# A change to a kernel

A Trainium2 kernel in raw Bass. Each change is traced through the code before it is run; then its result is given, and at the end why.

## The inputs

From the reference program:

~~~python
D_MODEL = 1024
BATCH = 1
SEQ = 1024
DEPTH = 1
DEC_BATCH = 8
DEC_SEQ = 16
PAST_LEN = 256
CHUNK = 64
MIX_WIDTH = D_MODEL
SSD_WIDTH = MIX_WIDTH // 2
SSD_HEAD_DIM = 64
SSD_HEADS = SSD_WIDTH // SSD_HEAD_DIM
SSD_GROUPS = 2
SSD_REP = SSD_HEADS // SSD_GROUPS
SSD_STATE = 128
SSD_CONV = 4
SSD_BLOCK = 64
SSD_XBC = SSD_WIDTH + 2 * SSD_GROUPS * SSD_STATE
SSD_NORM_GROUP = SSD_WIDTH // SSD_GROUPS
SSD_NORM_EPS = 1e-5
ATT_WIDTH = MIX_WIDTH - SSD_WIDTH
ATT_HEAD_DIM = 64
ATT_HEADS = ATT_WIDTH // (2 * ATT_HEAD_DIM)
ATT_V_DIM = 2 * ATT_HEAD_DIM
ATT_NORM_EPS = 1e-5
Q_BLOCK = 128
ROPE_THETA = 10000.0
MEM_LEN = 256
MEM_HEADS = 4
MEM_HEAD_DIM = D_MODEL // MEM_HEADS
FFN_HIDDEN = -(-8 * D_MODEL // (3 * 256)) * 256
NORM_EPS = 1e-6
IN_COLS = SSD_WIDTH + SSD_XBC + SSD_HEADS + 3 * ATT_WIDTH
kernel_name = 'hybrid_ssd_diffattn_stream_step'
~~~

The reference program's inputs, by name, type and shape:

~~~text
x_prompt: float32 [1, 1024, 1024]
x_sample: float32 [8, 16, 1024]
cache_attn_k: float32 [1, 8, 256, 4, 2, 64]
cache_attn_v: float32 [1, 8, 256, 4, 128]
state_ssm: float32 [1, 8, 8, 64, 128]
state_conv: float32 [1, 8, 3, 1024]
cache_mem_k: float32 [1, 8, 256, 4, 256]
cache_mem_v: float32 [1, 8, 256, 4, 256]
mem_prompt: float32 [1, 256, 1024]
w_in: float32 [1, 1024, 3080]
conv_w: float32 [1, 4, 1024]
conv_b: float32 [1, 1024]
dt_bias: float32 [1, 8]
a_log: float32 [1, 8]
d_skip: float32 [1, 8]
ssm_norm_w: float32 [1, 512]
lam_q1: float32 [1, 64]
lam_k1: float32 [1, 64]
lam_q2: float32 [1, 64]
lam_k2: float32 [1, 64]
subln_w: float32 [1, 128]
w_out: float32 [1, 1024, 1024]
g_mem: float32 [1, 1024]
wq_x: float32 [1, 1024, 1024]
wk_x: float32 [1, 1024, 1024]
wv_x: float32 [1, 1024, 1024]
wo_x: float32 [1, 1024, 1024]
g_pre_mix: float32 [1, 1024]
g_post_mix: float32 [1, 1024]
g_pre_x: float32 [1, 1024]
g_post_x: float32 [1, 1024]
g_pre_ffn: float32 [1, 1024]
g_post_ffn: float32 [1, 1024]
w_gate: float32 [1, 1024, 2816]
w_up: float32 [1, 1024, 2816]
w_down: float32 [1, 2816, 1024]
~~~

## The kernel

This version passes the check below. Parts that the changes do not touch are left out, as marked.

~~~python
from contextlib import ExitStack
import numpy as np
import concourse.bass as bass
from concourse import mybir
P = 128
D = 1024
KT = D // P
SEQ, DB, DS, PAST, MEM = 1024, 8, 16, 256, 256
NS = DB * DS
NTOK = SEQ + NS
NT = NTOK // P
NC = 384
CH = NTOK // NC
FT = 2816 // P
NG = FT // 2
H, DH = 4, 128
SH, SP_ = 8, 64
# ... lines 18 to 26 left out
I_TM, I_XB, I_WO, I_WQ, I_WX, I_FF = 0, 32, 40, 48, 56, 64
N_ITEMS = I_FF + 6 * NG
# ... lines 29 to 37 left out
R_DTB, R_ALOG, R_DSK, R_LAM = 0, 8, 16, 24
R_END = 280
def build(nc, xT, memT, wall, wdt, consts, vecs, rows, kc, vc, h0, sconv, cmk, cmv,
          y_o, k_o, v_o, ssm_o, conv_o, mk_o, mv_o, zs_d, q_d, h_d):
    with ExitStack() as ctx:
        def sb(name, shape, dt=F32):
            return ctx.enter_context(nc.sbuf_tensor(name, shape, dt))
        def sem(name):
            return ctx.enter_context(nc.semaphore(name))
# ... lines 47 to 83 left out
        T.update(overlay([("NL", [P, KT, NTOK], F32R)],
                         [("NLf", [P, KT, NTOK], F32)],
                         [("yA2", [P, 2, 512], F32), ("E", [P, SH, P], F32), ("MT", [P, SH, P], F32),
# ... lines 87 to 107 left out
        T.update(overlay([("sq0", [P, 2, NC], F32), ("sq1", [P, 2, NC], F32), ("rstd", [P, NC], F32),
# ... lines 109 to 113 left out
                         [("xs", [P, 512], F32), ("xdt", [P, 512], F32), ("ST", [P, 512], F32), ("zt", [P, 512], F32),
                          ("xdd", [P, 512], F32),
                          ("sm", [P, 128], F32), ("yoT", [P, 512], F32)],
# ... lines 117 to 122 left out
        dt_t = sb("dt_t", [P, NT, SH])
        ad_t = sb("ad_t", [P, NT, SH])
        row = sb("row", [P, R_END])
# ... lines 126 to 128 left out
        TT = nc.vector.tensor_tensor
# ... lines 130 to 132 left out
        act_f = nc.scalar.activation
        mm = nc.tensor.matmul
        ident = cst[:, C_ID:C_ID + P]
        ld = {n: sem("ld_" + n) for n in ("cst", "vec", "row", "mem", "x0", "x1", "x2", "wdt", "scv", "h0", "Hb0", "xr")}
        w_raw = [sem(f"w_raw_in{i}") for i in range(2)]
        w_hi = sem("w_hi_done")
        w_ready = sem("w_ready")
        w_used = sem("w_used")
        setup = sem("setup_done")
        n_sq, n_pc, n_std, n_t, n_hi, n_lo, n_res = (sem("norm_" + x) for x in
                                                     ("squares", "pieces", "std", "scaled", "high", "ready", "residual"))
        p_sq, p_add, p_sum, p_std, p_t = (sem("post_" + x) for x in ("squares", "added", "sums", "std", "scaled"))
        lin_mm, lin_ev = sem("lin_mm"), sem("lin_evac")
        xb_mm, xb_ev = sem("xbc_mm"), sem("xbc_evac")
        tm_mm, tm_ev = sem("tm_mm"), sem("tm_evac")
        st_out = [sem(f"stage_out{i}") for i in range(4)]
        mem_mm, mem_ev, mem_out = sem("mem_mm"), sem("mem_evac"), sem("mem_out")
        dve_c, act_c = sem("dve_chain"), sem("act_chain")
        out_s = sem("out_stores")
# ... lines 152 to 208 left out
            if z:
                pe.wait_ge(p_std, z)
            mm(B[6][:, 0:NC], ones[:, :], g("sqa")[:, z % CH, :], start=True, stop=True).then_inc(p_sum, 1)
        def post_added(z):
            return 24 * (z // CH) + 12 + 4 * (z % CH) + 4
        def post_std(act, z):
            act.wait_ge(p_sum, z + 1)
            if z:
                act.wait_ge(p_t, z)
            act_f(g("rstdp")[:], B[6][:, 0:NC], ACT.Sqrt, bias=eps6[:, :], scale=1.0 / D).then_inc(p_std, 1)
        def post_dve(dve, z, src, res):
            dve.wait_ge(p_std, z + 1)
            dlink(dve, nc.vector.reciprocal(g("rstdp")[:], g("rstdp")[:]))
            TT(src, src, g("rstdp")[:].unsqueeze(1).broadcast_to([P, KT, NC]), ALU.mult).then_inc(p_t, 1)
            dve.wait_ge(p_t, z + 1)
            TT(res, res, src, ALU.add).then_inc(n_res, 1)
        def cs(c):
            return slice(NC * c, NC * c + NC)
        def lin_unit(pe, base, turn, q, xh, xl):
            blk, c, s = q // 12, q % 12 // 4, q % 4
            if c == 0:
                pe.wait_ge(w_ready, base + 4 * blk + s + 1)
            pe.wait_ge(lin_ev, 24 * turn + q + 1)
            three(B[q % 4][:, 0:NC],
                  [(whi[s][:, P * k:P * k + P], wlo[s][:, P * k:P * k + P], xh[:, k, cs(c)], xl[:, k, cs(c)])
                   for k in range(KT)],
                  release=((0,) if (c == 0 and s == 0) or (c == CH - 1 and s) else ())).then_inc(lin_mm, 1)
        def lin_dst(dst, q):
            blk, c, s = q // 12, q % 12 // 4, q % 4
            return dst[:, 4 * blk + s, cs(c)]
        def lin_copy(act, turn, q, dst):
            act.wait_ge(lin_mm, 24 * turn + q + 1)
            act_f(lin_dst(dst, q), B[q % 4][:, 0:NC], ACT.Copy).then_inc(lin_ev, 1)
        def lin_post(act, turn, pair, q, dst, gain):
            act.wait_ge(lin_mm, 24 * turn + q + 1)
            n = 24 * pair + q
            if n:
                act.wait_ge(p_add, n)
            act_f(g("sqt")[:], B[q % 4][:, 0:NC], ACT.Square).then_inc(p_sq, 1)
            m = 4 * (q // 12) + q % 4
            act_f(lin_dst(dst, q), B[q % 4][:, 0:NC], ACT.Copy, scale=vec[:, gain + m:gain + m + 1]).then_inc(lin_ev, 1)
        def post_add(dve, pair, q):
            dve.wait_ge(p_sq, 24 * pair + q + 1)
            a = g("sqa")[:, q % 12 // 4, :]
            if q < 12 and q % 4 == 0:
                CP(a, g("sqt")[:]).then_inc(p_add, 1)
            else:
                dve.wait_ge(p_add, 24 * pair + q)
                TT(a, a, g("sqt")[:], ALU.add).then_inc(p_add, 1)
        def yA(t):
            return g("yA2")[:, t % 2, :]
        def tok(t):
            return slice(P * t, P * t + P)
        def bc(ap, shape):
            return ap.broadcast_to(shape)
        def tm_no(kind, jj, t):
            return 18 * kind + 9 * jj + t
        s_dt, s_dtm, s_dtc, s_dtu = sem("dt_ready"), sem("dt_mm"), sem("dt_copies"), sem("dt_act")
# ... lines 267 to 272 stand in the diff
                               "ydiag", "states", "state", "yraw", "yrms", "ynorm", "ytrans", "yout"))
        ld_z = sem("ld_z")
        s_yo1, s_yo2, s_xb8, s_nb = sem("ssd_yoff_t"), sem("ssd_yoff_copy"), sem("ssd_xddb"), sem("ssd_newstate")
        s_nbm = sem("ssd_newstate_mm")
        ld_qk = [sem(f"ld_qk{i}") for i in range(2)]
        ld_v = sem("ld_v")
        a_lo, a_oc, b_kn, b_pn = sem("att_qk_low"), sem("att_out"), sem("smp_new_keys"), sem("smp_new_values")
        a_tr, a_tre, a_S, a_nb, a_exp, a_att, a_T, a_Te, a_pv, a_o, a_on, a_yt, a_yte = (
            sem("att_" + n) for n in ("qk_trans", "qk_copy", "scores", "max", "exp", "probs", "ptrans", "pcopy", "pv",
                                      "ocopy", "onorm", "otrans", "oout"))
        ld_kb = [sem(f"ld_kc{i}") for i in range(DB // 2)]
        b_q, b_S, b_nb, b_exp, b_p, b_T, b_Te, b_pv, b_o, b_ot, b_ote = (
            sem("smp_" + n) for n in ("qbd", "scores", "max", "exp", "probs", "ptrans", "pcopy", "pv", "ocopy", "otrans",
                                      "otok"))
        x_qh, x_ql, mk_h, mk_l = (sem("x_" + n) for n in ("q_high", "q_low", "k_high", "k_low"))
        ld_mkv = sem("ld_mem_kv")
        ld_ck, ld_cv = ([sem(f"ld_mem_cache_{x}{i}") for i in range(2)] for x in ("keys", "values"))
        x_S, x_nb, x_exp, x_p, x_T, x_Te, x_pv, x_o = (
            sem("x_" + n) for n in ("scores", "max", "exp", "probs", "ptrans", "pcopy", "pv", "out"))
        y_q, y_S, y_nb, y_exp, y_p, y_T, y_Te, y_pv, ys_o = (
            sem("xs_" + n) for n in ("qbd", "scores", "max", "exp", "probs", "ptrans", "pcopy", "pv", "out"))
        f_up, f_sg, f_hr, f_hh, f_hl, f_dn, f_de = (
            sem("ffn_" + n) for n in ("up", "silu", "hidden", "high", "low", "down", "down_add"))
        h_out, y_out = sem("h_store"), sem("y_store")
        rp_c, a_rs, ld_vs = sem("rope_chain"), sem("att_rms"), sem("ld_vs")
        block = ctx.enter_context(nc.Block())
        @block.sync
        def _(sp):
            sp.dma_start(vec[:], vecs).then_inc(ld["vec"], 16)
            sp.dma_start(g("H")[:, :, cs(0)], xT[:, :, cs(0)]).then_inc(ld["x0"], 16)
            for i in range(2):
                sp.dma_start(raw[i][:], wall[i]).then_inc(w_raw[i], 16)
            for c in range(1, CH):
                sp.dma_start(g("H")[:, :, cs(c)], xT[:, :, cs(c)]).then_inc(ld[f"x{c}"], 16)
            sp.dma_start(row[:], rows.partition_broadcast(P)).then_inc(ld["row"], 16)
            sp.dma_start(cst[:], consts).then_inc(ld["cst"], 16)
            def weights(n0, n1):
                with sp.Fori(n0 // 2, n1 // 2) as i:
                    for s in range(2):
                        sp.wait_ge(w_ready, 2 * i + s - 1)
                        sp.dma_start(raw[s][:], wall[2 * i + s]).then_inc(w_raw[s], 16)
            weights(2, I_WO + 2)
            sp.wait_ge(a_exp, 2 * H * (NT - 1))
            for b in range(6):
                if b == 5:
                    sp.wait_ge(b_q, 1)
                sp.dma_start(g(f"Kb{b}")[:, :, 0:PAST], kc[b]).then_inc(ld_kb[b // 2], 16)
                sp.dma_start(g(f"Vb{b}")[:], vc[b].rearrange("(t p) c -> p t c", p=P)).then_inc(ld_kb[b // 2], 16)
            sp.wait_ge(b_pv, 4)
            for c in range(CH):
                sp.dma_start(g("H")[:, :, cs(c)], xT[:, :, cs(c)]).then_inc(ld["xr"], 16)
            weights(I_WO + 2, I_WX + 2)
            sp.wait_ge(lin_mm, 48)
            sp.dma_start(g("mkT")[:], mk_o).then_inc(ld_mkv, 16)
            sp.dma_start(g("mvt")[:], mv_o.rearrange("(t p) c -> p t c", p=P)).then_inc(ld_mkv, 16)
            for b in range(DB):
                if b >= 2:
                    sp.wait_ge(y_S, b - 1)
                sp.dma_start(g(f"cK{b % 2}")[:], cmk[b]).then_inc(ld_ck[b % 2], 16)
                if b >= 2:
                    sp.wait_ge(y_pv, b - 1)
                sp.dma_start(g(f"cV{b % 2}")[:], cmv[b].rearrange("(t p) c -> p t c", p=P)).then_inc(ld_cv[b % 2], 16)
            weights(I_WX + 2, N_ITEMS)
        @block.gpsimd
        def _(pool):
            pool.memset(one[:], 1.0).then_inc(w_hi, 1)
            pool.wait_ge(w_hi, 1)
            def split(n, s, first):
                pool.wait_ge(w_raw[s % 2], 16 * (n // 2 + 1) if first else (n - s % 2) * 8 + 16)
                if not first:
                    pool.wait_ge(w_used, n - 3)
                pool.tensor_tensor(whi[s][:], raw[s % 2][:], bc(one[:, 0:1], [P, WI]), ALU.mult).then_inc(w_hi, 1)
                pool.wait_ge(w_hi, n + 2)
# ... lines 346 to 352 stand in the diff
                split(n, n % 4, False)
        @block.tensor
        def _(pe):
            pe.wait_ge(setup, 1)
            pre_pe(pe, P_MIX, NC)
            pre_pe(pe, P_MIX + 1, NC)
            def tm_chunk(kind, jj):
                s = 2 * jj
                pe.wait_ge(w_ready, I_TM + 8 * kind + 2 * jj + 2)
                for t in range(NT):
                    if kind + jj == 0:
                        if t == 1:
                            pre_pe(pe, P_MIX + 2, NC)
                        pe.wait_ge(n_lo, t // 3 + 1)
                    pe.wait_ge(tm_ev, tm_no(kind, jj, t) + 1)
                    three(B[(9 * jj + t) % 6][:, 0:256],
                          [(g("NH")[:, k, tok(t)], g("NL")[:, k, tok(t)],
                            whi[s + k // 4][:, 256 * (k % 4):256 * (k % 4) + 256],
                            wlo[s + k // 4][:, 256 * (k % 4):256 * (k % 4) + 256]) for k in range(KT)],
                          release=((0,) if t == 0 and kind + jj else (4,) if t == NT - 1 else ())).then_inc(tm_mm, 1)
            def mem_k(m):
                pe.wait_ge(w_ready, I_TM + 8 * (m // 4) + 4 + m % 4 + 1)
                if m >= 2:
                    pe.wait_ge(mem_ev, m - 1)
                three(B[6 + m % 2][:, 0:MEM], [(whi[m % 4][:, tok(k)], wlo[m % 4][:, tok(k)], g("mhi")[:, k, :],
                                                g("mlo")[:, k, :]) for k in range(KT)], release=(0,)).then_inc(mem_mm, 1)
            def mem_v(j):
                s = 2 * (j % 2)
                pe.wait_ge(w_ready, I_TM + 16 + 8 * (j // 2) + 4 + 2 * (j % 2) + 2)
                for t in range(2):
                    n = KT + 2 * j + t
                    pe.wait_ge(mem_ev, n - 1)
                    three(B[6 + n % 2][:, 0:256],
                          [(g("mhi")[:, k, tok(t)], g("mlo")[:, k, tok(t)],
                            whi[s + k // 4][:, 256 * (k % 4):256 * (k % 4) + 256],
                            wlo[s + k // 4][:, 256 * (k % 4):256 * (k % 4) + 256]) for k in range(KT)],
                          release=((0,) if t == 0 else (4,))).then_inc(mem_mm, 1)
            for kind in range(4):
                tm_chunk(kind, 0)
                if kind == 0:
                    pre_pe(pe, P_MEM, MEM)
                tm_chunk(kind, 1)
                if kind == 0:
                    pe.wait_ge(n_lo, P_MEM + 1)
                if kind == 3:
                    pe.wait_ge(s_dt, 1)
                for i in range(4):
                    if kind < 2:
                        mem_k(4 * kind + i)
                    elif i % 2:
                        mem_v(2 * (kind - 2) + i // 2)
                if kind == 2:
                    pe.wait_ge(s_wdt, 1)
                    pe.wait_ge(mem_ev, 12)
                    for c in range(CH):
                        if c == 2:
                            pe.wait_ge(s_dtc, 1)
                        three(B[6 + c % 2][0:SH, 0:NC],
                              [(g("wdh")[:, k, :], g("wdl")[:, k, :], g("NH")[:, k, cs(c)], g("NL")[:, k, cs(c)])
                               for k in range(KT)]).then_inc(s_dtm, 1)
                    pe.wait_ge(s_dtc, CH)
                    for t in range(NT):
                        m = nc.tensor.transpose(B[7][:, SH * t:SH * t + SH], g("dtr")[0:SH, tok(t)], ident[0:SH, 0:SH])
                    m.then_inc(s_dtm, 1)
            pe.wait_ge(tm_ev, 6 + 72)
            with pe.Fori(0, KT // 4) as i:
                for s in range(4):
                    pe.wait_ge(w_ready, I_XB + s + 1 + 4 * i)
                    for c in range(CH):
                        pe.wait_ge(xb_ev, 3 * s + c + 1 + 12 * i)
                        three(B[3 * (s % 2) + c][:, 0:NC],
# ... lines 424 to 436 stand in the diff
                smp = t == NT - 1
                tri = cst[:, C_TS:C_TS + P] if smp else cst[:, C_TP:C_TP + P]
                blk = cst[:, C_BS:C_BS + P] if smp else ones[:, :]
                if t:
                    pe.wait_ge(s_mt, t)
                    pe.wait_ge(s_xb, t)
                mm(B[2][:, 256:264], tri, ad_t[:, t, :], start=True, stop=True)
                mm(B[2][:, 264:272], blk, ad_t[:, t, :], start=True, stop=True)
                if smp:
                    for b in range(DB):
                        mm(B[2][:, 272 + 8 * b:280 + 8 * b], bc(cst[:, C_BB + b:C_BB + b + 1], [P, P]), ad_t[:, t, :],
                           start=True, stop=True)
                for gr in range(2):
                    mm(B[2][:, tok(gr)], XC[:, 4 + gr, tok(t)], XC[:, 6 + gr, tok(t)], start=True, stop=True)
                for j in range(4):
                    nc.tensor.transpose(B[3][:, tok(j)], XC[:, j, tok(t)], ident)
                if t >= 2:
                    pe.wait_ge(s_yte, t - 1)
                for j in range(2):
                    m = nc.tensor.transpose(B[4][:, tok(j)], XC[:, 4 + j, tok(t)], ident)
                m.then_inc(s_p1, 1)
            def from_state(t):
                if t:
                    pe.wait_ge(s_yA, t)
                if t < NT - 1:
                    pe.wait_ge(s_stu, t + 1)
                    for gr in range(2):
                        m = mm(B[5][:, 256 * gr:256 * gr + 256], XC[:, 6 + gr, tok(t)], g("ST")[:, 256 * gr:256 * gr + 256],
                               start=True, stop=True)
                    m.then_inc(s_off, 1)
                else:
                    pe.wait_ge(ld["h0"], 16)
                    for b in range(DB):
                        for j in range(4):
                            lo = P * t + DS * b
                            m = mm(B[5][:, P * j + DS * b:P * j + DS * b + DS], g("h0t")[:, b, tok(j)],
                                   XC[:, 6 + j // 2, lo:lo + DS], start=True, stop=True)
                    m.then_inc(s_yo1, 1)
                    pe.wait_ge(s_yo2, 1)
                    for j in range(4):
                        m = nc.tensor.transpose(B[5][:, tok(j)], g("yoT")[:, tok(j)], ident)
                    m.then_inc(s_off, 1)
            def y_turn(t):
                pe.wait_ge(s_y, t + 1)
# ... lines 481 to 487 stand in the diff
                if t + 1 < NT:
                    first_sums(t + 1)
                pe.wait_ge(s_mt, t + 1)
                pe.wait_ge(s_xdt, t + 1)
                for h in range(SH):
                    m = mm(B[6][:, SP_ * h:SP_ * h + SP_], g("MT")[:, h, :], g("xdt")[:, SP_ * h:SP_ * h + SP_],
                           start=True, stop=True)
                m.then_inc(s_yd, 1)
                pe.wait_ge(s_xdd, t + 1)
                pe.wait_ge(s_xb, t + 1)
                if t < NT - 1:
                    for gr in range(2):
                        m = mm(B[7][:, 256 * gr:256 * gr + 256], g("Btm")[:, gr, :], g("xdd")[:, 256 * gr:256 * gr + 256],
                               start=True, stop=True)
                    m.then_inc(s_stm, 1)
                if t:
                    y_turn(t - 1)
                if t + 1 < NT:
                    first(t + 1)
            pe.wait_ge(s_yte, NT - 1)
            y_turn(NT - 1)
            def new_state(b):
                pe.wait_ge(s_xb8, b + 1)
                if b >= 2:
                    pe.wait_ge(s_nb, b - 1)
                for gr in range(2):
                    m = mm(B[b % 2][:, 256 * gr:256 * gr + 256], g("Btm")[:, gr, :],
                           yA(b)[:, 256 * gr:256 * gr + 256], start=True, stop=True)
                m.then_inc(s_nbm, 1)
            pe.wait_ge(s_yA, NT)
            for t in range(NT):
                if t < DB:
                    new_state(t)
                for w in range(2):
                    n = 2 * t + w
                    pe.wait_ge(ld_qk[t % 2], 32 * (t // 2 + 1))
                    if n >= 2:
                        pe.wait_ge(a_tre, n - 1)
                        pe.wait_ge(a_lo, n - 1)
                    for h in range(H):
                        m = nc.tensor.transpose(B[6 + w][:, tok(h)], g(f"qkr{t % 2}")[:, w, tok(h)], ident)
                    m.then_inc(a_tr, 1)
            pe.wait_ge(a_tre, 2 * NT)
            pe.wait_ge(a_lo, 2 * NT - 2)
            pe.wait_ge(ld_v, 16)
            pe.wait_ge(s_nb, DB)
            pe.wait_ge(s_yte, NT)
            def scores(u):
                t, h = divmod(u, H)
                W = P * (t + 1)
                for c in range(2):
                    if u:
                        pe.wait_ge(a_exp, 2 * (u - 1) + c + 1)
                    r = slice(64 * c, 64 * c + 64)
                    for w0 in range(0, W, 512):
                        w1 = min(W, w0 + 512)
                        o = bank[c][:, w0:w1]
# ... lines 545 to 627 left out
            def first(q):
                if q % 4 == 0 and q < 12:
                    pe.wait_ge(n_lo, SPLIT_Y + q // 4 + 1)
                lin_unit(pe, I_WO, 0, q, YH, NL)
# ... lines 632 to 738 left out
            def third(q):
                if q % 4 == 0 and q < 12:
                    pe.wait_ge(n_lo, SPLIT_OX + q // 4 + 1)
                lin_unit(pe, I_WX, 2, q, NH, NL)
# ... lines 743 to 747 left out
            with pe.Fori(0, (NG - 1) // 2) as i:
# ... lines 749 to 753 left out
            pe.wait_ge(w_ready, N_ITEMS)
# ... lines 755 to 769 left out
        def _(act):
# ... lines 771 to 819 left out
            act_f(row[:, R_LAM:R_LAM + 2], row[:, R_LAM:R_LAM + 2], ACT.Exp).then_inc(s_dtu, 1)
            act_f(row[:, R_ALOG:R_ALOG + SH], row[:, R_ALOG:R_ALOG + SH], ACT.Exp).then_inc(s_dtu, 1)
# ... lines 822 to 833 left out
            for c in range(CH):
                act.wait_ge(s_dtm, c + 1)
                act_f(g("dtr")[0:SH, cs(c)], B[6 + c % 2][0:SH, 0:NC], ACT.Copy).then_inc(s_dtc, 1)
            D6 = g("dts")
            act.wait_ge(s_dt, 1)
            act_f(D6[:, :, 1], D6[:, :, 0], ACT.Abs).then_inc(s_dtu, 1)
            act.wait_ge(s_dtu, 4)
            act_f(D6[:, :, 2], D6[:, :, 1], ACT.Exp, scale=-1.0).then_inc(s_dtu, 1)
# ... lines 842 to 849 left out
            act.wait_ge(s_dt, 2)
            act.dma_start(g("cvi")[:], sconv).then_inc(ld["scv"], 16)
            act.wait_ge(ld["scv"], 16)
            def xp_s(m):
                return g(f"xp{m % 2}")[:, 3 + SEQ:XP].rearrange("p (b s) -> p b s", b=DB)
            def silu(m):
                act.wait_ge(cv_done, m + 1)
                if m == 0:
                    for i in range(4):
                        act.wait_ge(st_out[i], 32)
                act_f(g("XC")[:, m, :], g("acc")[:], ACT.Silu).then_inc(xc_done, 1)
            for m in range(KT):
                if m >= 2:
                    act.wait_ge(cv_done, m - 1)
                act_f(xp_s(m)[:, :, 0:3], g("cvi")[:, m, :].rearrange("p (b s) -> p b s", b=DB), ACT.Copy)
                for c in range(CH):
                    act.wait_ge(xb_mm, 3 * m + c + 1)
                    src = B[3 * (m % 2) + c]
                    if c < 2:
                        act_f(g(f"xp{m % 2}")[:, 3 + NC * c:3 + NC * c + NC], src[:, 0:NC], ACT.Copy).then_inc(xb_ev, 1)
                    else:
                        w = SEQ - NC * c
                        act_f(g(f"xp{m % 2}")[:, 3 + NC * c:3 + SEQ], src[:, 0:w], ACT.Copy)
                        act_f(xp_s(m)[:, :, 3:], src[:, w:NC].rearrange("p (b s) -> p b s", b=DB), ACT.Copy).then_inc(xb_ev, 1)
                if m:
                    silu(m - 1)
            silu(KT - 1)
            act.dma_start(conv_o, g("cvo")[:]).then_inc(cv_out, 16)
            act.dma_start(g("h0t")[:], h0).then_inc(ld["h0"], 16)
            act.wait_ge(cv_out, 16)
            act.wait_ge(xc_done, KT)
            sm = g("sm")
            def y_rms(t):
                act.wait_ge(s_yA, t + 1)
                if t:
                    act.wait_ge(s_y, t)
                for gr in range(2):
                    x = act_f(g("sqs")[:, 256 * gr:256 * gr + 256], yA(t)[:, 256 * gr:256 * gr + 256], ACT.Square,
                              accum_out=sm[:, 112 + gr:113 + gr])
                alink(act, x)
                alink(act, act_f(sm[:, 114:116], sm[:, 112:114], ACT.Ln, bias=eps5[:, :], scale=1.0 / 256))
                act_f(sm[:, 116:118], sm[:, 114:116], ACT.Exp, scale=-0.5).then_inc(s_ysq, 1)
            def y_evac(t):
                act.wait_ge(s_yt, t + 1)
                for j in range(4):
                    x = act_f(g("YT")[:, j, tok(t)], B[4][:, tok(j)], ACT.Copy, scale=vec[:, V_SSM + j:V_SSM + j + 1])
                x.then_inc(s_yte, 1)
            for t in range(NT):
                smp = t == NT - 1
                if t:
                    act.wait_ge(s_yA, t)
                act.dma_start(g("zt")[:], zs_d[P * t:P * t + P, :]).then_inc(ld_z, 16)
                if smp:
                    act.dma_start(ssm_o[0], g("ST")[:]).then_inc(out_s, 16)
                act.wait_ge(s_p1, t + 1)
                if t:
                    act.wait_ge(s_stm, t)
                act_f(g("Btm")[:].rearrange("p a n -> p (a n)"), B[4][:, 0:256], ACT.Copy)
                act_f(g("xs")[:], B[3][:, :], ACT.Copy).then_inc(s_xb, 1)
                act.wait_ge(s_cols, t + 1)
# ... lines 910 to 917 stand in the diff
                if t:
                    y_rms(t - 1)
                    y_evac(t - 1)
            y_rms(NT - 1)
            y_evac(NT - 1)
            def load_qk(t):
                if t >= 2:
                    act.wait_ge(a_tr, 2 * t - 2)
                act.dma_start(g(f"qkr{t % 2}")[:, 0, :], q_d[P * t:P * t + P, :]).then_inc(ld_qk[t % 2], 16)
                act.dma_start(g(f"qkr{t % 2}")[:, 1, :], k_o[P * t:P * t + P, :]).then_inc(ld_qk[t % 2], 16)
            load_qk(0)
            act.wait_ge(out_s, 16)
            load_qk(1)
            act.wait_ge(mem_out, 32)
            for t in range(NT):
                for w in range(2):
                    n = 2 * t + w
                    act.wait_ge(a_tr, n + 1)
                    if t < NT - 1:
                        dst = g("QTt" if w == 0 else "KTt")[:, :, tok(t)]
                    else:
                        dst = g("QTs" if w == 0 else "KTs")[:]
                    act_f(dst, B[6 + w][:, :].rearrange("p (h q) -> p h q", h=H), ACT.Copy).then_inc(a_tre, 1)
                if t + 2 < NT:
                    load_qk(t + 2)
                if t == DB - 1:
                    act.wait_ge(s_nb, DB)
                    act.dma_start(ssm_o[1:1 + DB].rearrange("b n q -> n b q"), g("h0t")[:]).then_inc(out_s, 16)
            act.wait_ge(out_s, 32)
            act.dma_start(g("V")[:], v_o.rearrange("(t p) c -> p t c", p=P)).then_inc(ld_v, 16)
            act.wait_ge(a_tr, 2 * NT)
            asm = g("at_sm")
            def exps(u):
                t, h = divmod(u, H)
                W = P * (t + 1)
                a = 8 * (u % 2)
                for c in range(2):
                    act.wait_ge(a_nb, 2 * u + c + 1)
                    if u >= 2:
                        act.wait_ge(a_att, u - 1)
                    act_f(g(f"E{c}{u % 2}")[:, 0:W], bank[c][:, 0:W], ACT.Exp, bias=asm[:, a + c:a + c + 1], scale=0.125,
                          accum_out=asm[:, a + 2 + c:a + 3 + c]).then_inc(a_exp, 1)
            def copy_pt(u):
                act.wait_ge(a_T, u + 1)
                if u:
                    act.wait_ge(a_pv, u)
                W = P * (u // H + 1)
                for w0 in range(0, W, 512):
                    w1 = min(W, w0 + 512)
                    x = act_f(g("PTs")[:, w0:w1], B[4 + w0 // 512][:, 0:w1 - w0], ACT.Copy)
                x.then_inc(a_Te, 1)
            def o_norm(t):
                act.wait_ge(a_oc, t + 1)
                if t:
                    act.wait_ge(a_on, t)
                for h in range(H):
                    x = act_f(g("osq")[:, tok(h)], g("on")[:, tok(h)], ACT.Square, accum_out=asm[:, 40 + h:41 + h])
                alink(act, x)
                alink(act, act_f(asm[:, 44:48], asm[:, 40:44], ACT.Ln, bias=eps5[:, :], scale=1.0 / DH))
                act_f(asm[:, 48:52], asm[:, 44:48], ACT.Exp, scale=-0.5).then_inc(a_rs, 1)
# ... lines 978 to 1001 left out
            def s_exp(b):
                a = 8 * (b % 2)
                act.wait_ge(b_nb, b + 1)
                act_f(g("Es")[:, b % 2, :], B[b % 2][:, 0:PAST + DS], ACT.Exp, bias=asm[:, a:a + 1], scale=0.125,
# ... lines 1006 to 1068 left out
            def x_exps(t):
# ... lines 1070 to 1072 left out
                for h in range(H):
                    act_f(g(f"xE{t % 2}")[:, h, :], B[h // 2][:, MEM * (h % 2):MEM * (h % 2) + MEM], ACT.Exp,
                          bias=xm[:, 4 + h:5 + h], scale=1.0 / 16, accum_out=xm[:, 8 + h:9 + h]).then_inc(x_exp, 1)
            def y_exps(b):
# ... lines 1077 to 1079 left out
                act_f(g(f"sE{b % 2}")[:, :], B[6][0:64, 0:MEM], ACT.Exp, bias=xm[0:64, 17:18], scale=1.0 / 16,
# ... lines 1081 to 1153 left out
        def _(dve):
# ... lines 1155 to 1163 left out
            nc.vector.memset(cred[:, 4:5], 0.0).then_inc(xb_ev, 6)
# ... lines 1165 to 1168 left out
            dve.wait_ge(ld["row"], 16)
            lq = row[:, R_LAM:R_LAM + 256].rearrange("p (a b d) -> p a b d", a=2, b=2)
            link(TT(lq[:, :, 0, :], lq[:, :, 0, :], lq[:, :, 1, :], ALU.mult))
            link(nc.vector.tensor_reduce(lams[:], lq[:, :, 0, :], AX, ALU.add))
            CP(row[:, R_LAM:R_LAM + 2], lams[:]).then_inc(setup, 1)
            dve.wait_ge(s_dtu, 3)
            TT(g("wdl")[:], g("wdr")[:], g("wdh")[:].bitcast(F32), ALU.subtract).then_inc(s_wdt, 1)
            link(TT(nlam[:], row[:, R_LAM + 1:R_LAM + 2], row[:, R_LAM:R_LAM + 1], ALU.subtract))
            link(TS(nlam[:], nlam[:], -0.2, None, ALU.add))
            link(TS(row[:, R_ALOG:R_ALOG + SH], row[:, R_ALOG:R_ALOG + SH], -1.0, None, ALU.mult))
# ... lines 1179 to 1182 left out
            for kind in (1, 2):
                for jj in range(2):
# ... lines 1185 to 1188 left out
                    for t in range(NT):
# ... lines 1190 to 1192 left out
                        cos = bc(cst[:, C_COS + 32 * t:C_COS + 32 * t + 32].unsqueeze(1), [P, 8, 32])
                        sin = bc(cst[:, C_SIN + 32 * t:C_SIN + 32 * t + 32].unsqueeze(1), [P, 8, 32])
# ... lines 1195 to 1207 left out
            TT(D6[:, :, 0].rearrange("p (t h) -> p t h", h=SH), B[7][:, 0:72].rearrange("p (t h) -> p t h", h=SH),
               bc(row[:, R_DTB:R_DTB + SH].unsqueeze(1), [P, NT, SH]), ALU.add).then_inc(s_dt, 1)
            dve.wait_ge(s_dtu, 6)
            u, e, ln = D6[:, :, 0], D6[:, :, 2], D6[:, :, 3]
            t1, t2 = D6[:, :, 4], D6[:, :, 5]
            link(TS(t1, e, 1.0, None, ALU.add))
            link(TS(t1, t1, -1.0, 1e-30, ALU.add, ALU.max))
            link(nc.vector.reciprocal(t2, t1))
            link(TT(t2, t2, e, ALU.mult))
            link(TT(t2, t2, ln, ALU.mult))
            link(TS(t1, e, 5.9e-8, None, ALU.min))
            link(TT(t2, t2, t1, ALU.max))
            link(TS(t1, u, 0.0, None, ALU.max))
            link(TT(dt_t[:].rearrange("p t h -> p (t h)"), t1, t2, ALU.add))
            TT(ad_t[:], dt_t[:], bc(row[:, R_ALOG:R_ALOG + SH].unsqueeze(1), [P, NT, SH]), ALU.mult).then_inc(s_dt, 1)
            dve.wait_ge(s_dt, 2)
            for i in range(2):
                link(nc.vector.memset(g(f"xp{i}")[:, 0:3], 0.0))
            acc = g("acc")
            accs = acc[:, SEQ:NTOK].rearrange("p (b s) -> p b s", b=DB)
            for m in range(KT):
                x = g(f"xp{m % 2}")
                xs_ = x[:, 3 + SEQ:XP].rearrange("p (b s) -> p b s", b=DB)
                dve.wait_ge(xb_ev, 6 + 3 * (m + 1))
                if m:
                    dve.wait_ge(xc_done, m)
                w = [vec[:, V_CW + 4 * m + j:V_CW + 4 * m + j + 1] for j in range(4)]
                cb = vec[:, V_CB + m:V_CB + m + 1]
                TS(acc[:, 0:SEQ], x[:, 0:SEQ], w[0], cb, ALU.mult, ALU.add)
                link(TS(accs, xs_[:, :, 0:DS], w[0], cb, ALU.mult, ALU.add))
                for j in range(1, 4):
                    STT(out=acc[:, 0:SEQ], in0=x[:, j:j + SEQ], scalar=w[j], in1=acc[:, 0:SEQ], op0=ALU.mult, op1=ALU.add)
                    if j < 3:
                        link(STT(out=accs, in0=xs_[:, :, j:j + DS], scalar=w[j], in1=accs, op0=ALU.mult, op1=ALU.add))
                    else:
                        STT(out=accs, in0=xs_[:, :, j:j + DS], scalar=w[j], in1=accs, op0=ALU.mult, op1=ALU.add)
                CP(g("cvo")[:, m, 0:3], x[:, SEQ:SEQ + 3])
                CP(g("cvo")[:, m, 3:27].rearrange("p (b s) -> p b s", b=DB), xs_[:, :, DS:DS + 3]).then_inc(cv_done, 1)
            dve.wait_ge(xc_done, KT)
            dve.wait_ge(cv_out, 16)
            sm, E, MT, xs, xdt, xdd, ST = (g(n) for n in ("sm", "E", "MT", "xs", "xdt", "xdd", "ST"))
            def heads(ap):
                return ap.rearrange("p (h q) -> p h q", h=SH)
            def y_scale(t):
                dve.wait_ge(s_ysq, t + 1)
                y = yA(t).rearrange("p (a q) -> p a q", a=2)
                TT(y, y, bc(sm[:, 116:118].unsqueeze(2), [P, 2, 256]), ALU.mult).then_inc(s_y, 1)
            nc.vector.memset(ST[:], 0.0).then_inc(s_stu, 1)
            for t in range(NT):
                smp = t == NT - 1
                tri = cst[:, C_TS:C_TS + P] if smp else cst[:, C_TP:C_TP + P]
                y = yA(t)
                dve.wait_ge(s_p1, t + 1)
                if t:
                    dve.wait_ge(s_mt, t)
                if smp:
                    CP(sm[:, 48:112], B[2][:, 272:336])
                link(CP(sm[:, 0:16], B[2][:, 256:272]))
# ... lines 1266 to 1281 stand in the diff
                if t >= 2:
                    dve.wait_ge(s_yt, t - 1)
# ... lines 1284 to 1290 stand in the diff
                dve.wait_ge(s_yd, t + 1)
                link(TT(y, y, B[6][:, :], ALU.add))
                if not smp:
                    dve.wait_ge(s_stm, t + 1)
                    TT(ST[:], ST[:], B[7][:, :], ALU.add).then_inc(s_stu, 1)
                dve.wait_ge(ld_z, 16 * (t + 1))
                TT(y, y, g("zt")[:], ALU.mult).then_inc(s_yA, 1)
# ... lines 1298 to 1303 stand in the diff
                TS(yA(b), xdd[:], cst[:, C_BB + b:C_BB + b + 1], None, ALU.mult).then_inc(s_xb8, 1)
            asm = g("at_sm")
            dve.wait_ge(mem_out, 32)
            part(0)
            for t in range(NT - 1):
                b = t
                if b + 1 < DB:
                    part(b + 1)
                hb = g("h0t")[:, b, :]
                link(TT(heads(hb), heads(hb), bc(sm[:, 48 + 8 * b:56 + 8 * b].unsqueeze(2), [P, SH, SP_]), ALU.mult))
                dve.wait_ge(s_nbm, b + 1)
                TT(hb, hb, B[b % 2][:, :], ALU.add).then_inc(s_nb, 1)
                for w in range(2):
                    dve.wait_ge(a_tre, 2 * t + w + 1)
                    hi = g("QTt" if w == 0 else "KTt")[:, :, tok(t)]
                    TT(g("QL" if w == 0 else "KL")[:, :, tok(t)], B[6 + w][:, :].rearrange("p (h q) -> p h q", h=H),
                       hi.bitcast(F32), ALU.subtract).then_inc(a_lo, 1)
            def maxes(u):
                t, h = divmod(u, H)
                W = P * (t + 1)
                a = 8 * (u % 2)
                for c in range(2):
                    dve.wait_ge(a_S, 2 * u + c + 1)
                    link(nc.vector.memset(bank[c][0:64, W - 64:W], BIG))
                    link(nc.vector.tensor_reduce(asm[:, a + 4 + c:a + 5 + c], bank[c][:, 0:W], AX, ALU.max))
                    TS(asm[:, a + c:a + c + 1], asm[:, a + 4 + c:a + 5 + c], -0.125, None, ALU.mult).then_inc(a_nb, 1)
            def r0(t):
                return asm[:, 32 + 4 * (t % 2):36 + 4 * (t % 2)]
            def probs(u):
                t, h = divmod(u, H)
                W = P * (t + 1)
                a = 8 * (u % 2)
                dve.wait_ge(a_exp, 2 * u + 2)
                nc.vector.reciprocal(r0(t)[:, h:h + 1], asm[:, a + 2:a + 3])
                link(nc.vector.reciprocal(asm[:, a + 7:a + 8], asm[:, a + 3:a + 4]))
                link(TT(asm[:, a + 7:a + 8], asm[:, a + 7:a + 8], nlam[:, :], ALU.mult))
                link(TT(asm[:, a + 7:a + 8], asm[:, a + 7:a + 8], asm[:, a + 2:a + 3], ALU.mult))
                if u >= 2:
                    dve.wait_ge(a_T, u - 1)
                STT(out=g(f"ATT{u % 2}")[:, 0:W], in0=g(f"E1{u % 2}")[:, 0:W], scalar=asm[:, a + 7:a + 8],
                    in1=g(f"E0{u % 2}")[:, 0:W], op0=ALU.mult, op1=ALU.add).then_inc(a_att, 1)
            on = g("on")[:].rearrange("p (h e) -> p h e", h=H)
            def o_copy(t):
                dve.wait_ge(a_pv, H * (t + 1) if t < NT - 1 else U + 1)
                if t:
                    dve.wait_ge(a_yt, t)
                b6 = B[6][:, :].rearrange("p (h e) -> p h e", h=H)
                if t < NT - 1:
                    TT(on, b6, bc(r0(t).unsqueeze(2), [P, H, DH]), ALU.mult).then_inc(a_oc, 1)
                else:
                    CP(on, b6).then_inc(a_oc, 1)
            def o_scale(t):
                dve.wait_ge(a_rs, t + 1)
                TT(on, on, bc(asm[:, 48:52].unsqueeze(2), [P, H, DH]), ALU.mult).then_inc(a_on, 1)
            U = H * (NT - 1)
            dve.wait_ge(out_s, 32)
            dve.wait_ge(a_tre, 2 * NT)
            maxes(0)
# ... lines 1362 to 1469 left out
            def x_probs(t):
# ... lines 1471 to 1473 left out
                TT(e, e, bc(xm[:, 12:16].unsqueeze(2), [P, H, MEM]), ALU.mult).then_inc(x_p, 1)
# ... lines 1475 to 1566 left out
def kernel(x_prompt, x_sample, cache_attn_k, cache_attn_v, state_ssm, state_conv, cache_mem_k, cache_mem_v,
# ... lines 1568 to 1629 left out
    ssm = o["ssm"].transpose(0, 2, 1).reshape(1 + DB, SH, SP_, P)
# ... lines 1631 to 1636 left out
~~~

## The check

Each version is built for the chip and then run in the instruction-level simulator with its race detector on. The run must end, and the outputs must be finite and agree with the reference within bounds. A version can fail by a data race, a semaphore race, a deadlock, NaN or inf, wrong values, a read of memory that it has not written, or a refusal by the build. The simulator fills memory that was never written with NaN and refuses most reads of bytes that still belong to an earlier tile.

## Change 1, to the kernel above

~~~diff
--- before.py
+++ after.py
@@ -267,6 +267,7 @@
         s_wdt = sem("wdt_split")
         s_pad = sem("conv_pads")
         cv_done, xc_done, cv_out = sem("conv_done"), sem("xbc_ready"), sem("conv_out")
+        s_xsd = sem("ssd_skip")
         (s_cbm, s_p1, s_cols, s_exps, s_D, s_E, s_xb, s_mt, s_xdt, s_xdd, s_off, s_yd, s_stm, s_stu, s_yA, s_ysq,
          s_y, s_yt, s_yte) = (sem("ssd_" + n) for n in
                               ("masked", "first", "cols", "exps", "diff", "decay", "copies", "mixed", "xdt", "xdd", "yoff",
@@ -346,7 +347,27 @@
                 pool.tensor_tensor(wlo[s][:], raw[s % 2][:], whi[s][:].bitcast(F32), ALU.subtract).then_inc(w_ready, 1)
             for n in range(4):
                 split(n, n, True)
-            with pool.Fori(1, N_ITEMS // 4) as i:
+            with pool.Fori(1, I_WO // 4) as i:
+                for s in range(4):
+                    split(4 * i + s, s, False)
+            for s in range(3):
+                split(I_WO + s, s, False)
+            def by_head(ap):
+                return ap.rearrange("p (h q) -> p h q", h=SH)
+            xs, xdt, xdd = by_head(g("xs")[:]), by_head(g("xdt")[:]), by_head(g("xdd")[:])
+            for t in range(NT):
+                pool.wait_ge(s_xb, t + 1)
+                if t:
+                    pool.wait_ge(s_yd, t)
+                pool.tensor_tensor(xdt, xs, bc(dt_t[:, t, :].unsqueeze(2), [P, SH, SP_]), ALU.mult).then_inc(s_xdt, 1)
+                pool.wait_ge(s_xdt, t + 1)
+                pool.wait_ge(s_exps, t + 1)
+                if t:
+                    pool.wait_ge(s_stm, t)
+                pool.tensor_tensor(xdd, xdt, bc(g("sm")[:, 40:48].unsqueeze(2), [P, SH, SP_]), ALU.mult).then_inc(s_xdd, 1)
+                pool.tensor_tensor(xs, xs, bc(row[:, R_DSK:R_DSK + SH].unsqueeze(2), [P, SH, SP_]), ALU.mult).then_inc(s_xsd, 1)
+            split(I_WO + 3, 3, False)
+            with pool.Fori(I_WO // 4 + 1, N_ITEMS // 4) as i:
                 for s in range(4):
                     split(4 * i + s, s, False)
             for n in range(N_ITEMS // 4 * 4, N_ITEMS):
@@ -424,13 +445,11 @@
                               [(whi[s][:, P * k:P * k + P], wlo[s][:, P * k:P * k + P], g("NH")[:, k, cs(c)],
                                 g("NL")[:, k, cs(c)]) for k in range(KT)],
                               release=((0,) if c == 0 else ())).then_inc(xb_mm, 1)
-            pe.wait_ge(xc_done, KT)
-            pe.wait_ge(s_dt, 1)
             XC = g("XC")
             def first_sums(t):
                 tri = cst[:, C_TS:C_TS + P] if t == NT - 1 else cst[:, C_TP:C_TP + P]
                 if t:
-                    pe.wait_ge(s_D, t)
+                    pe.wait_ge(s_D, 2 * t)
                 for h in range(SH):
                     mm(B[h // 4][:, tok(h % 4)], bc(ad_t[:, t, h:h + 1], [P, P]), tri, start=True, stop=True)
             def first(t):
@@ -481,7 +500,10 @@
                 for j in range(4):
                     m = nc.tensor.transpose(B[4][:, tok(j)], yA(t)[:, tok(j)], ident)
                 m.then_inc(s_yt, 1)
+            pe.wait_ge(s_dt, 2)
+            pe.wait_ge(xb_ev, 6 + 3 * KT)
             first_sums(0)
+            pe.wait_ge(xc_done, KT)
             first(0)
             for t in range(NT):
                 from_state(t)
@@ -910,8 +932,10 @@
                 if smp:
                     act_f(sm[:, 48:112], sm[:, 48:112], ACT.Exp)
                 act_f(sm[:, 24:48], sm[:, 0:24], ACT.Exp).then_inc(s_exps, 1)
-                act.wait_ge(s_D, t + 1)
-                act_f(g("E")[:], g("E")[:], ACT.Exp).then_inc(s_E, 1)
+                for i in range(2):
+                    act.wait_ge(s_D, 2 * t + i + 1)
+                    e = g("E")[:, 4 * i:4 * i + 4, :]
+                    act_f(e, e, ACT.Exp).then_inc(s_E, 1)
                 if smp:
                     act.wait_ge(s_yo1, 1)
                     act_f(g("yoT")[:], B[5][:, :], ACT.Copy).then_inc(s_yo2, 1)
@@ -1266,16 +1290,12 @@
                 TT(sm[:, 16:24], sm[:, 8:16], sm[:, 0:8], ALU.subtract).then_inc(s_cols, 1)
                 for h in range(SH):
                     m = TS(E[:, h, :], B[h // 4][:, tok(h % 4)], sm[:, h:h + 1], 0.0, ALU.subtract, ALU.min)
-                m.then_inc(s_D, 1)
-                dve.wait_ge(s_xb, t + 1)
-                TT(heads(xdt[:]), heads(xs[:]), bc(dt_t[:, t, :].unsqueeze(2), [P, SH, SP_]), ALU.mult).then_inc(s_xdt, 1)
+                    if h % 4 == 3:
+                        m.then_inc(s_D, 1)
                 TT(g("cbm")[:], B[2][:, 0:256].rearrange("p (a l) -> p a l", a=2), bc(tri.unsqueeze(1), [P, 2, P]),
                    ALU.mult).then_inc(s_cbm, 1)
-                dve.wait_ge(s_xdt, t + 1)
-                dve.wait_ge(s_exps, t + 1)
-                TT(heads(xdd[:]), heads(xdt[:]), bc(sm[:, 40:48].unsqueeze(2), [P, SH, SP_]), ALU.mult).then_inc(s_xdd, 1)
                 dve.wait_ge(s_cbm, t + 1)
-                dve.wait_ge(s_E, t + 1)
+                dve.wait_ge(s_E, 2 * t + 2)
                 TT(MT[:].rearrange("p (a r) l -> p a r l", a=2), E[:].rearrange("p (a r) l -> p a r l", a=2),
                    bc(g("cbm")[:].unsqueeze(2), [P, 2, 4, P]), ALU.mult).then_inc(s_mt, 1)
                 dve.wait_ge(s_off, t + 1)
@@ -1284,7 +1304,8 @@
                 m = TT(heads(y), heads(B[5][:, :]), bc(sm[:, 24:32].unsqueeze(2), [P, SH, SP_]), ALU.mult)
                 if not smp:
                     m = TT(heads(ST[:]), heads(ST[:]), bc(sm[:, 32:40].unsqueeze(2), [P, SH, SP_]), ALU.mult)
-                link(TT(heads(xs[:]), heads(xs[:]), bc(row[:, R_DSK:R_DSK + SH].unsqueeze(2), [P, SH, SP_]), ALU.mult))
+                link(m)
+                dve.wait_ge(s_xsd, t + 1)
                 link(TT(y, y, xs[:], ALU.add))
                 if t:
                     y_scale(t - 1)
@@ -1298,6 +1319,7 @@
             dve.wait_ge(s_yA, NT)
             y_scale(NT - 1)
             dve.wait_ge(s_yt, NT)
+            dve.wait_ge(s_xdd, NT)
             def part(b):
                 if b >= 2:
                     dve.wait_ge(s_nbm, b - 1)
~~~

### Trace

1. The hunks in order.
   - Hunk 1: new semaphore `s_xsd`.
   - Hunk 2, gpsimd: the single split loop becomes items up to `I_WO`, three splits 40, 41, 42, then NT=9 trips of work on `xs`, `xdt`, `xdd` (semaphores `s_xdt`, `s_xdd`, `s_xsd`), then split 43, then the remaining items.
   - Hunk 3, tensor: the `xc_done`/`s_dt` waits leave this place, and `first_sums` waits `s_D` at 2t.
   - Hunk 4, tensor: waits `s_dt` 2 and `xb_ev` 30, then `first_sums(0)` into B[0] and B[1], then `xc_done`.
   - Hunk 5, scalar: Exp of `E` in two halves, two `s_E` increments.
   - Hunk 6, vector: `s_D` twice per trip; `xdt` and `xdd` work removed; `s_E` wait at 2t+2.
   - Hunk 7, vector: the `xs` scaling removed, `link(m)` and a wait on `s_xsd`.
   - Hunk 8, vector: a wait on `s_xdd` NT before `part`.

2. Coverage of the split items. `I_WO` is 40. `Fori(1, 10)` splits 4..39, `range(3)` splits 40, 41, 42, then 43, then `Fori(11, ...)` starts at 44. No item is missed or repeated. The `w_hi` wait `n + 2` still fits, since the new tensor_tensor ops do not increment `w_hi`.

3. Can the three early splits complete before the SSD work? Each begins with `pool.wait_ge(w_raw[s % 2], (n - s % 2) * 8 + 16)`.
   - n=40, s=0: 336 on `w_raw[0]`, which is 21 loads (items 0, 2, ..., 40).
   - n=41, s=1: (41-1)*8+16 = 336 on `w_raw[1]`, 21 loads (items 1, 3, ..., 41).
   - n=42, s=2: 42*8+16 = 352 on `w_raw[0]`, 22 loads, so item 42 must have been loaded.

4. Which loads does sync issue by then? Items 0 and 1 come from the initial pair. `weights(2, I_WO + 2)` is `Fori(1, 21)`, with i = 1..20 and item 2*i+s, so the last trip loads 40 and 41. `w_raw[0]` therefore reaches 16 + 20*16 = 336, and `w_raw[1]` also 336. The next printed sync line is `sp.wait_ge(a_exp, 2 * H * (NT - 1))`, that is a_exp >= 64. Item 42 is only the first load of the later `weights(I_WO + 2, I_WX + 2)`, after the cache loads and `b_pv` 4. The printed sync calls cover 2..41, 42..57 and 58 onward, so they account for every item once, and the counts in `split` match exactly those loads. The wait for 352 stays short by 16 until sync gets past `a_exp` 64.

5. Can `a_exp` reach 64 without the gpsimd SSD work? `a_exp` is incremented by `exps(u)`, after `act.wait_ge(a_nb, ...)`. `a_nb` comes from `maxes`, after `a_S` from the tensor engine's scores. In tensor program order those scores follow the whole SSD loop and `pe.wait_ge(s_nb, DB)`. In trip t=0 of the SSD loop stands `pe.wait_ge(s_xdt, t + 1)`, that is s_xdt >= 1. After hunk 6 the vector engine no longer increments `s_xdt`; the sole remaining increment is the gpsimd `xdt` op, which stands after `split(42)` in the gpsimd stream. The cycle is:
   - gpsimd `split(42)` waits for `w_raw[0]` 352;
   - sync, before loading item 42, waits for `a_exp` 64;
   - scalar's `a_exp` needs tensor's scores;
   - tensor waits for `s_xdt` 1;
   - gpsimd issues that op only after `split(42)`.

6. Could gpsimd pass the wait out of order? Each engine has one instruction stream, and the PSUM page of the Trainium skill calls the GpSimdE queue strict FIFO. The `xdt` op stands behind the `w_raw[0]` wait, so it cannot be issued past it. The semaphore value is an exact 336 whatever the DMA timing, so no schedule escapes.

7. Was the wait harmless before? In the earlier version gpsimd also reached item 42 and stopped there until sync resumed, but the vector engine supplied `s_xdt` and `s_xdd`, so attention could proceed. The move of those increments behind item 42 closes the cycle.

8. The other engines in that state. Vector at t=0 does the `E` subtraction, `cbm` and `MT`, then `dve.wait_ge(s_off, 1)`. `from_state(0)` supplies that after `s_stu` 1. Vector then stops at `dve.wait_ge(s_xsd, 1)`, also fed only by gpsimd. Scalar finishes its first trip, and at t=1 reaches `act.wait_ge(s_yA, 1)`, which vector cannot supply. Every engine is blocked.

9. Does something fail before the stall? Early `first_sums(0)`: it writes B[0] and B[1], which were last used as xbc banks 3*(s%2)+c. `xb_ev` starts at 6 by `memset(...).then_inc(xb_ev, 6)` and gets 3*8 = 24 increments, so the wait at 30 means all banks are evacuated. The operand `ad_t` is written by the op that brings `s_dt` to 2, and that value is awaited. No race here.

10. Halves of `E`. Scalar waits `s_D` 1 and reads heads 0..3, then waits 2 and reads heads 4..7. While it works in place on heads 0..3, vector writes heads 4..7, which are disjoint bytes. The increment on head 3 stands last of its four in a FIFO engine. The `MT` op waits `s_E` 2 at t=0 and 18 at t=8, which matches two increments per trip. `first_sums(1)` waits `s_D` 2, so vector has finished reading both B[0] and B[1]. That closes.

11. The gpsimd operands. `xs`, `xdt`, `xdd`, `sm`, `dt_t` and `row` are all in SBUF, so the rule against GpSimd in PSUM is respected. `dt_t` was written before `s_dt` 2, and gpsimd's `s_xb` wait follows `s_p1`, which follows tensor's `s_dt` 2 wait. The `xs` scaling comes after the `s_xdt` wait, so the read of `xs` has completed. Had the loop run, `xdt` at trip t waits `s_yd` t and `xdd` waits `s_stm` t, which cover the tensor reads. For t=8, vector waits `s_xdd` 9 before `part` reads `xdd`. For the overwrite of `xs` by scalar at t+1, `s_yA` t+1 follows vector's last read of it. These places close.

12. `split(40)` and `split(41)` need `w_used` 37 and 38, and `split(42)` needs 39. Some release sites are left out, so their exact values are not settled here, but the finding does not depend on them: even if all are satisfied, the `w_raw[0]` wait of 352 is not.

13. Weighing. The one fault found is certain on every schedule: gpsimd waits for weight item 42, which sync will load only after attention, while attention lies behind the SSD work that gpsimd now owns. Nothing traced before the stall races or reads unwritten bytes. The forecast is a deadlock in the first SSD trip.

Verdict before the run: it deadlocks (chance of passing: 3 in 100).

### Result

The version deadlocked.

~~~text
DeadlockException: Deadlock detected!
simulate(): machine quiescent with 38 timeline(s) still parked — deadlock:
  Core 0: PL waits for SP, SP waits for ACT, ACT waits for DVE, DVE waits for PL.
  The program has branches, so an instruction said to be still to come may never run.
  Core 0: PL is stuck at I-266 (EventSemaphore, just before kernel.py:345): w_raw_in0 (Sem112) is 336 and must be >= 352. SP I-117 (DMACopy, kernel.py:314) 
~~~

## Trying a fix

Steps 4 and 5 of the trace found this fault. The message's `w_raw_in0` at 336 against 352 is the wait of `split(42)`, and its ring PL, SP, ACT, DVE closes at the same gpsimd and sync waits. With sync's loads as they stand, only items 40 and 41 can precede the SSD loop, so here 42 joins 43 behind it.

~~~diff
--- before.py
+++ after.py
@@ -351,5 +351,5 @@
                 for s in range(4):
                     split(4 * i + s, s, False)
-            for s in range(3):
+            for s in range(2):
                 split(I_WO + s, s, False)
             def by_head(ap):
@@ -367,5 +367,6 @@
                 pool.tensor_tensor(xdd, xdt, bc(g("sm")[:, 40:48].unsqueeze(2), [P, SH, SP_]), ALU.mult).then_inc(s_xdd, 1)
                 pool.tensor_tensor(xs, xs, bc(row[:, R_DSK:R_DSK + SH].unsqueeze(2), [P, SH, SP_]), ALU.mult).then_inc(s_xsd, 1)
-            split(I_WO + 3, 3, False)
+            for s in range(2, 4):
+                split(I_WO + s, s, False)
             with pool.Fori(I_WO // 4 + 1, N_ITEMS // 4) as i:
                 for s in range(4):
~~~

Items 40 and 41 need 336 on each `w_raw`, which the loads before the `a_exp` wait supply. The SSD trips then run, and items 42 and 43 follow in the same order, so the `w_hi` and `w_ready` counts keep. Sync needs `w_ready` 41 and 42 to load 42 and 43, which splits 40 and 41 give. The remaining risk is a race in the moved work or an unseen release count; the printed waits appear to cover it. Chance of passing: 88 in 100.

The patched version passed the check.

The run confirms that the SSD trips, the later splits and the moved work pass the check; it was not run on a chip. The patch cures the fault and gives up only the place of split 42 ahead of the SSD work. The message's ring is not quite the cycle of step 5: it closes at the same gpsimd and sync waits, but passes from scalar to vector to gpsimd, where step 5 goes through tensor. Another place to mend might be sync's `weights(2, I_WO + 2)`, extended by one trip, with the later call's start moved to match; it rests on a buffer layout in left-out lines.

## Why change 1 failed

A wait may stand ahead of work that other engines need only if its count can be reached without that work. That rule follows from the code and the message. Before the change vector computed `xdt` and `xdd` and scaled `xs` itself, so gpsimd could stop at item 42 harmlessly. The Trainium skill's page on debugging hangs lists an unsatisfiable set of semaphore waits as a cause, so a chip would hang too (not run).

The trace in hindsight. The forecast of a deadlock was right, and steps 3 to 5 decided it; the message shows the same stop at `split(42)` and sync's wait for scalar, and closes its ring through vector waiting for gpsimd, as in step 8. Step 12 left `w_used` open because some release sites are not printed; the message settles that the stop is at the load count. The patched version, which keeps the `E` halves, the early `first_sums(0)` and the moved gpsimd work, also bears out steps 9 to 11 in the simulator.

To carry over. When work that other engines wait for moves onto an engine that also consumes a prefetched stream, compare the stream items it must take first with those the loader issues before each of its waits, and check whether any wait ahead of a needed item depends on the moved work.
